# A change to a kernel

A Trainium2 kernel in raw Bass. Each change is traced through the code before it is run; then its result is given, and at the end why.

## The inputs

From the reference program:

~~~python
D_MODEL = 1024
BATCH = 1
SEQ = 512
DEPTH = 2
GRID_W = 64
NA_HEADS = 8
NA_HEAD_DIM = 64
NA_WIN_ROWS = 8
NA_WIN_COLS = 16
NA_W = NA_HEADS * NA_HEAD_DIM
RET_HEADS = 4
RET_QK_DIM = 128
RET_V_DIM = 256
RET_CHUNK = 128
RET_QK_W = RET_HEADS * RET_QK_DIM
RET_V_W = RET_HEADS * RET_V_DIM
ROPE_BASE = 10000.0
IN_SIZES = (NA_W, NA_W, NA_W, RET_QK_W, RET_QK_W, RET_V_W, RET_V_W, D_MODEL, D_MODEL)
IN_SPLITS = tuple(int(s) for s in np.cumsum(IN_SIZES)[:-1])
D_IN = int(sum(IN_SIZES))
D_FF = 2816
CONV_W = 3
PLE_DIM = 256
LN_EPS = 1e-5
GN_EPS = 1e-6
DEEPNORM_ALPHA = (2.0 * DEPTH) ** 0.25
DEEPNORM_BETA = (8.0 * DEPTH) ** -0.25
DEPTH_2 = 1
D_MIX = D_MODEL
D_POOL = D_MIX // 2
D_SSM = D_MIX - D_POOL
POOL_WINDOWS = (2, 4, 8, 16)
N_POOL_GROUPS = len(POOL_WINDOWS)
POOL_GROUP = D_POOL // N_POOL_GROUPS
SSM_GROUP = 16
N_SSM_GROUPS = D_SSM // SSM_GROUP
SSM_STATE = 64
D_FF_2 = -(-8 * D_MODEL // (3 * 256)) * 256
RMS_EPS = 1e-6
DT_MIN = 1e-3
DT_MAX = 1e-1
def setup_inputs(seed=0):
    out = dict(first_inputs(seed))
    for name, value in second_inputs(seed + 1).items():
        if name != "x":
            out[name + "_2"] = value
    return out
def setup_inputs(seed=0):
    import zlib
    import numpy as np
    out = dict(_drawn_inputs(seed))
    spreads = {}
    factors = {'na_rpb': 48.0,
     'ret_decay_b': 21.408,
     'w_branch_a': 5.518,
     'conv_b': 8.0,
     'norm_mix_2': 6.115,
     'pool_scale_2': 6.814,
     'lam_re_2': 64.0,
     'lam_im_2': 42.6,
     'log_dt_2': 43.52,
     'b_re_2': 60.344,
     'b_im_2': 60.392,
     'c_re_2': 59.288,
     'c_im_2': 59.08,
     'b_glu_2': 200.0,
     'norm_ffn_2': 16.581,
     'norm_final_2': 22.443,
     'ret_decay_f': 23.848,
     'ln1_b': 8.0,
     'ln2_b': 8.0}
    for name, (base, spread) in spreads.items():
        noise = np.random.default_rng([zlib.crc32(name.encode()), seed]).standard_normal(out[name].shape)
        drawn = base * np.exp(spread * noise) if base else spread * noise
        out[name] = __import__('jax').numpy.asarray(drawn.astype(out[name].dtype))
    for name, factor in factors.items():
        out[name] = (out[name] * factor).astype(out[name].dtype)
    return out
~~~

## The kernel

This version passes the check below. Parts that the changes do not touch are left out, as marked.

~~~python
import concourse.bass as bass
from concourse import mybir
from contextlib import ExitStack
F32 = mybir.dt.float32
F32R = mybir.dt.float32r
ALU = mybir.AluOpType
ACT = mybir.ActivationFunctionType
P = 128
T = 512
D = 1024
KT = D // P
DEPTH = 2
# ... lines 13 to 17 left out
FT = FF // P
PLE_T = 2
ALPHA = (2.0 * DEPTH) ** 0.25
# ... lines 21 to 42 left out
MIX = DEPTH
# ... lines 44 to 49 left out
N_UNITS = DEPTH * LAYER_U + MIX_U
# ... lines 51 to 74 left out
def build(nc, a, out):
    ctx = ExitStack()
    with ctx:
        at = [nc.sbuf_base]
        def place(name, shape, dt=F32, offset=None):
            size = 4
            for s in shape[1:]:
                size *= s
            if offset is None:
                offset, at[0] = at[0], at[0] + (size + 31) // 32 * 32
            return nc.alloc_sbuf_tensor_at(name, shape, dt, offset=offset)
        def sem(name):
            return ctx.enter_context(nc.semaphore(name))
# ... lines 88 to 93 left out
        z_at = at[0]
# ... lines 95 to 101 left out
        lnp = place("lnp", [P, DEPTH, 4, KT])
        convp = place("convp", [P, DEPTH, 4, 2 * FT])
        decay = place("decay", [P, 2, DEPTH * RET_H])
        decay_a = place("decay_a", [P, 2 * DEPTH * RET_H])
        decay_b = place("decay_b", [P, 2 * DEPTH * RET_H])
# ... lines 107 to 120 left out
        tmp_at = at[0]
        yb_hi = place("yb_hi", [P, KT, T], F32R)
        ya_hi = place("ya_hi", [P, 4, T], F32R)
        p_at = at[0]
        p_raw = place("p_raw", [P, PLE_T, T])
        p_hi = place("p_hi", [P, PLE_T, T], F32R, offset=a_at + 32768)
        p_lo = place("p_lo", [P, PLE_T, T], F32R, offset=a_at + 36864)
        s_t = place("s_t", [P, 8, 3 * P], offset=z_at)
        pr_hi = place("pr_hi", [P, 4, T], F32R, offset=z_at)
        pr_lo = place("pr_lo", [P, 4, T], F32R, offset=z_at + 8192)
        bias = place("bias", [P, 2, 3 * P], offset=z_at + 12288)
        na_q, na_k = (place(f"na_{n}", [P, T], F32R, offset=tmp_at + 2048 * i) for i, n in enumerate("qk"))
        r_v_lo = place("r_v_lo", [P, 4, RET_DV], F32R, offset=tmp_at)
        na_v = place("na_v", [P, CB, P], offset=tmp_at + 4096)
        r_q, r_k = (place(f"r_{n}", [P, T], offset=tmp_at + 6144 + 2048 * i) for i, n in enumerate("qk"))
        r_lo = [place(f"r_{n}_lo", [P, T], F32R, offset=tmp_at + 6144 + 2048 * i) for i, n in enumerate("qk")]
        r_tmp = place("r_tmp", [P, T], offset=tmp_at + 10240)
        na_lo = [place(f"na_{n}_lo", [P, T], F32R, offset=tmp_at + 12288 + 2048 * i) for i, n in enumerate("qk")]
        r_v = place("r_v", [P, 4, RET_DV], F32R, offset=tmp_at + 12288)
        r_hi = [place(f"r_{n}_hi", [P, T], F32R, offset=tmp_at + 16384 + 2048 * i) for i, n in enumerate("qk")]
        sg = place("sg", [P, 2, T], offset=tmp_at + 16384)
        pt = place("pt", [P, 2, 3 * P], offset=tmp_at + 20480)
        o_n = place("o_n", [P, 4, RET_DV], offset=tmp_at + 23552)
# ... lines 144 to 149 stand in the diff
        p_sig = [place(f"p_sig{i}", [P, T], offset=a_at + 18432 + 2048 * i) for i in range(4)]
        g_hi = place("g_hi", [P, FT, T], F32R, offset=a_at)
        g_lo = place("g_lo", [P, FT, T], F32R, offset=a_at + FT * T * 4)
        at[0] = max(at[0], a_at + 2 * FT * T * 4)
        z_sum_at = at[0]
        z_sum = place("z_sum", [P, T])
        rms_sb = place("rms_sb", [P, T], offset=z_sum_at)
        abar_at = at[0]
        abar = place("abar", [P, 2, SP_T, SN])
        t_s1 = place("t_s1", [P, 4, NB], offset=abar_at)
        st = place("st", [P, 10, ST])
        powers = place("powers", [P, N_POW, 2, ST])
        mpar = place("mpar", [P, MPAR])
        rms_eps = place("rms_eps", [P, 1])
        dt = place("dt", [P, 4, SP_T + ST])
        assert at[0] <= nc.sbuf_usable_end, (at[0], nc.sbuf_usable_end)
        eig = [place(f"eig{i}", [P, LAM], offset=a_at + 16384 + LAM * 4 * i) for i in range(8)]
        lam = place("lam", [P, 2, LAM], offset=a_at + 16384 + LAM * 32)
        int_at = a_at + 16384 + LAM * 40
        eig_tmp = place("eig_tmp", [P, LAM], offset=a_at + 16384 + LAM * 48)
        exp2 = place("exp2", [P, LAM], mybir.dt.int32, offset=int_at)
        exp2_dt = place("exp2_dt", [P, SP_T + ST], mybir.dt.int32, offset=int_at + LAM * 4)
        xh_at = z_at - 2 * KT * T * 4
# ... lines 173 to 210 left out
        lg_now = small[:, 40:42]
        gn_st = place("gn_st", [P, 4, 6])
        gn_mv = place("gn_mv", [P, 4, 2])
        assert at[0] <= nc.sbuf_usable_end, (at[0], nc.sbuf_usable_end)
        psum = ctx.enter_context(nc.psum_tensor("psum", [P, 8, T], F32))
        bank = [psum[:, i, :] for i in range(8)]
        U_BANK, S_BANK, T_BANK, Y_BANK, O_BANK = bank[0:2], bank[2:4], bank[4:6], bank[6], bank[7]
        V_BANKS = psum[:, 2:6, :]
        PLE_BANK = (*T_BANK, Y_BANK, O_BANK)
        landed = [sem(f"unit_landed{i}") for i in range(RING)]
        hi_done = sem("unit_hi_done")
        lo_done = sem("unit_lo_done")
        unit_used = sem("unit_used")
        mid_done = sem("mid_unit_result_done")
        bank_free = [sem(f"unit_bank_free{i}") for i in range(2)]
        params_in = sem("params_in")
        x_in = [sem(f"x_in{i}") for i in range(5)]
        consts_set = sem("consts_set")
        x_hi, x_lo = sem("x_hi"), sem("x_lo")
        decay_step = sem("decay_step")
        delta_in, masks_in, cos_sin_in = sem("delta_in"), sem("masks_in"), sem("cos_sin_in")
        pe_params_in, decay_in = sem("ident_and_pick_in"), sem("decay_in")
        bias_in = sem("bias_in")
# ... lines 234 to 240 stand in the diff
        masked, nmax_ready = sem("scores_masked"), sem("neg_max_ready")
        exp_done, inv_ready, p_ready = sem("exp_done"), sem("row_inverse"), sem("probs_ready")
        pt_done, pt_ready, pv_done = sem("probs_turned"), sem("probs_t_ready"), sem("pv_done")
        ya_ready = sem("ya_ready")
        rope_in, rope_sin, rope_cos, rope_ready = (sem(f"rope_{n}") for n in ("in", "sin", "cos", "ready"))
        o_done, gn_stat, gn_aggr = sem("ret_out_done"), sem("gn_stats"), sem("gn_aggr")
        std_ready, ginv_ready, o_norm = sem("gn_std"), sem("gn_inv"), sem("ret_out_normed")
        ot_done, ot_read = sem("ret_out_turned"), sem("yb_ready")
        sig_ready = sem("silu_sigmoid")
        br_hi, br_lo = sem("branch_in_hi"), sem("branch_in_lo")
        merged, merged_hi, merged_lo = sem("merged"), sem("merged_hi"), sem("merged_lo")
        z_ready, mean_done, centred = sem("z_ready"), sem("mean_done"), sem("centred")
        z_summed, sq_summed, square_mean = sem("z_summed"), sem("squares_summed"), sem("square_mean_done")
        squared, sq_used = sem("squared"), sem("square_used")
        rstd_spread = sem("rstd_spread")
        lstd, lrstd, normed = sem("ln_std"), sem("ln_rstd"), sem("ln_normed")
        x_ready = sem("x_ready")
        p_in, p_hi_s, p_lo_s = sem("p_in"), sem("p_hi_done"), sem("p_lo_done")
        ple_term, zpre = sem("ple_term"), sem("z_pre_ready")
        conv_mid, conv_left = sem("conv_centre"), sem("conv_left")
        gelu_done, glu_done = sem("gelu_done"), sem("glu_done")
        g_hi_s, g_lo_s = sem("g_hi_done"), sem("g_lo_done")
        out_done = sem("out_done")
# ... lines 264 to 290 left out
        def free_before(L, r, i=0):
            return L * (LAYER_R // 2) + i + r // 2 + 1
        def after_result(L, r, i=0):
            return bank_free[r % 2], free_before(L, r, i) + 1
        @block.sync
        def _(sp):
# ... lines 297 to 309 left out
            sp.dma_start(delta[:, :], a["delta"]).then_inc(delta_in, 16)
# ... lines 311 to 323 left out
            mix_u = DEPTH * LAYER_U
            with sp.Fori(1, (mix_u + MP_U0) // RING) as n:
# ... lines 326 to 341 left out
            with sp.Fori((mix_u + GU_U0 + 2) // RING, N_UNITS // RING) as n:
# ... lines 343 to 350 left out
        def _(pool):
# ... lines 352 to 533 left out
            for L in range(DEPTH):
                base = L * LAYER_U // RING
                with pool.Fori(base + (0 if L else 8), base + OUT0 // RING + 1) as n:
                    for s in range(RING):
                        low_part(n, s)
                if L:
                    pool.wait_ge(mean_done, 2 * L)
# ... lines 541 to 545 left out
                with pool.Fori(base + OUT0 // RING + 3, base + down_round) as n:
                    for s in range(RING):
                        low_part(n, s)
                pool.wait_ge(mean_done, 2 * L + 1)
# ... lines 550 to 557 left out
            mixer_round = DEPTH * LAYER_U // RING
# ... lines 559 to 621 left out
            with pool.Fori(mixer_round + 6, mixer_round + (MDOWN_U0 + 10) // RING) as n:
# ... lines 623 to 634 left out
        def _(pe):
# ... lines 636 to 647 left out
            def feature_unit(L, u, r, rhs, ui=0, ri=0):
                take_unit(L, u, ui)
                dst = take_bank(L, r, ri)
# ... lines 651 to 655 left out
            def first_units(L, u, r, x_done, ui=0, ri=0, parts=x_parts):
                lag = 2
                for k in range(KT + lag):
                    for i in range(2):
# ... lines 660 to 662 left out
                        if c == 0:
                            take_unit(L, u + i, ui)
                            take_bank(L, r + i, ri)
# ... lines 666 to 670 left out
            def token_units(L, u, r, half, ui=0, ri=0):
                take_unit(L, u + half, ui)
                for b in range(4):
                    if half == 0 and b % 2 == 0:
                        take_bank(L, r + b // 2, ri)
# ... lines 676 to 683 left out
            def attention(L, t):
                it = L * 4 + t
                ui, ri = t * 12, t * 6
                def take_score(n):
                    pe.wait_ge(s_free[n % 2], it * 6 + (n // 2 + 1))
                    return S_BANK[n % 2]
                def scores(hh, js):
                    for r in range(2):
                        pe.wait_ge(*after_result(L, r, ri))
# ... lines 693 to 700 left out
                def turn_v():
                    pe.wait_ge(*after_result(L, 2, ri))
# ... lines 703 to 730 left out
                first_units(L, 0, 0, L * 2 * KT, ui, ri)
                feature_unit(L, 2, 2, x_parts, ui, ri)
# ... lines 733 to 735 left out
                feature_unit(L, 3, 3, x_parts, ui, ri)
# ... lines 737 to 740 left out
                feature_unit(L, 4, 4, x_parts, ui, ri)
# ... lines 742 to 745 left out
                token_units(L, 5, 5, 0, ui, ri)
# ... lines 747 to 750 left out
                token_units(L, 5, 5, 1, ui, ri)
# ... lines 752 to 760 left out
                feature_unit(L, 7, 7, x_parts, ui, ri)
                pv(6)
                pv(7)
                feature_unit(L, 8, 8, x_parts, ui, ri)
                pe.wait_ge(pr_lo_s, it * 4 + 4)
                for r in (5, 6):
                    pe.wait_ge(*after_result(L, r, ri))
# ... lines 768 to 775 left out
                feature_unit(L, 9, 9, x_parts, ui, ri)
                feature_unit(L, 10, 10, x_parts, ui, ri)
# ... lines 778 to 783 left out
                feature_unit(L, 11, 11, x_parts, ui, ri)
            def branches(L, i):
                ui, ri = i * 8, i * 5
                it = L * 2 + i
                for g in range(2):
                    feature_unit(L, BR0 + g, BR_R0 + g, x_parts, ui, ri)
                pe.wait_ge(br_lo, L * 3 + 1)
                for m in range(4):
# ... lines 792 to 794 left out
                    dst = take_bank(L, BR_R0 + 2 + m, ri)
# ... lines 796 to 799 left out
                for m in range(4):
                    feature_unit(L, BR0 + 4 + m, BR_R0 + 6 + m, lambda k: (yb_hi[:, k, :], yb_lo[:, k, :]), ui, ri)
            def mean(n, ready):
# ... lines 803 to 805 left out
                pe.matmul(S_BANK[0][:, :], mean_w[:, :], z[:, KT - 1, :], start=False, stop=True).then_inc(mean_done, 1)
            def square_sum(tile, first, last):
                for i in range(4):
                    mm = pe.matmul(S_BANK[1][32 * i:32 * i + 32, 0:P], mean_w[:, 0:32], tile[:, i * P:(i + 1) * P], start=first, stop=last)
                return mm
            def mean_square(n, total, last):
# ... lines 812 to 815 left out
                square_sum(last, False, True).then_inc(square_mean, 1)
# ... lines 817 to 874 left out
            def down_layer(L):
                down(L, DOWN0, DOWN_R0, lambda k: (g_lo_s, L * FT + (k + 1)))
                mean(L * 2 + 1, after_result(L, DOWN_R0 + KT - 1))
                if L == DEPTH - 1:
# ... lines 879 to 884 left out
            def mixer():
# ... lines 886 to 980 left out
                with pe.Fori(0, FT // 2) as j:
# ... lines 982 to 989 left out
            for L in range(DEPTH):
                with pe.Fori(0, 4) as t:
                    attention(L, t)
                with pe.Fori(0, 2) as i:
# ... lines 994 to 996 left out
                with pe.Fori(0, FT // 2) as j:
# ... lines 998 to 1002 left out
        def _(act):
            def round_ahead(L, u, i=0):
# ... lines 1005 to 1008 left out
                act.activation(w_hi[s][:, :, :], stage[s][:, :, :], ACT.Copy).then_inc(hi_done, 1)
            def unit_result(L, u, i=0):
                act.wait_ge(unit_used, L * LAYER_U + i + (u + 2))
            def attention(L, t):
                it = L * 4 + t
                ui = t * 12
                def copy_out(u, dst):
                    unit_result(L, u, ui)
                    act.activation(dst, U_BANK[u % 2][:, :], ACT.Copy).then_inc(rope_in, 1)
                def copy_blocks(u, dst, scale, done):
                    unit_result(L, u, ui)
                    act.activation(dst.rearrange("p (b r c) -> p b r c", b=CB, r=ROWS), block_view(U_BANK[u % 2][:, :]),
                                   ACT.Copy, scale=scale).then_inc(done, 1)
                def ret_score_hi(m):
                    act.wait_ge(s_free[m % 2], it * 6 + (4 + m // 2 + 2))
                    act.activation(pr_hi[:, m, :], pr[m % 2][:, :], ACT.Copy).then_inc(pr_hi_s, 1)
                def exps(hh):
                    act.wait_ge(nmax_ready, it * 2 + (hh + 1))
                    for j in range(CB):
                        i = 4 * hh + j
                        bs = kblocks(j)
                        s = s_t[:, i, bs[0] * P:(bs[-1] + 1) * P]
                        act.activation(s, s, ACT.Exp, bias=row_nmax[:, i:i + 1], accum_out=row_sum[:, i:i + 1])\
                            .then_inc(exp_done, 1)
                def probs_t(i):
                    bs = kblocks(i % CB)
                    act.wait_ge(pt_done, it * 8 + (i + 1))
                    if i >= 2:
                        act.wait_ge(pv_done, it * 8 + (i - 1))
                    act.activation(pt[:, i % 2, bs[0] * P:(bs[-1] + 1) * P],
                                   T_BANK[i % 2][:, bs[0] * P:(bs[-1] + 1) * P], ACT.Copy).then_inc(pt_ready, 1)
                act.wait_ge(unit_used, L * LAYER_U + t * 12 + 1)
                act.dma_start(bias[:, :, :].rearrange("p h n -> p (h n)"),
                              a["bias"][bass.ds(it, 1)].rearrange("s p n -> p (s n)")).then_inc(bias_in, 16)
                round_ahead(L, 0, ui)
                copy_blocks(0, na_q[:, :], NA_DH ** -0.5, na_hi)
                round_ahead(L, 1, ui)
                copy_blocks(1, na_k[:, :], 1.0, na_hi)
# ... lines 1047 to 1052 stand in the diff
                exps(0)
                round_ahead(L, 3, ui)
                copy_out(3, r_q[:, :])
                probs_t(0)
                probs_t(1)
                exps(1)
                round_ahead(L, 4, ui)
                copy_out(4, r_k[:, :])
                probs_t(2)
                probs_t(3)
                round_ahead(L, 5, ui)
                for k, x in enumerate((r_q, r_k)):
                    act.wait_ge(rope_ready, it * 2 + (k + 1))
                    act.activation(r_hi[k][:, :], x[:, :], ACT.Copy).then_inc(rope_hi, 1)
                probs_t(4)
                probs_t(5)
                round_ahead(L, 6, ui)
                unit_result(L, 6, ui)
                for r in (5, 6):
                    act.activation(r_v[:, 2 * (r - 5):2 * (r - 4), :].rearrange("p n c -> p (n c)"), U_BANK[r % 2][:, :], ACT.Copy)\
                        .then_inc(rv_hi, 1)
                probs_t(6)
                probs_t(7)
                for m in range(4):
                    ret_score_hi(m)
                for f in range(2):
# ... lines 1079 to 1081 left out
                    if f == 0:
                        act.wait_ge(pv_done, it * 8 + 8)
                        act.activation(ya[:, bass.ds(t, 1), :].rearrange("p s (r b c) -> p (s r) b c", r=ROWS, b=CB),
                                       Y_BANK[:, :].rearrange("p (b r c) -> p r b c", b=CB, r=ROWS), ACT.Copy)\
                            .then_inc(ya_ready, 1)
                round_ahead(L, 9, ui)
                act.wait_ge(gn_aggr, it * 4 + 4)
                act.activation(gn_std, gn_mv[:, :, 1], ACT.Sqrt, bias=gn_eps[:, :]).then_inc(std_ready, 1)
                for g in range(3):
                    if g:
                        round_ahead(L, 9 + g, ui)
                    unit_result(L, 9 + g, ui)
                    act.activation(gates[:, bass.ds(t * 3 + g, 1), :].rearrange("p s n -> p (s n)"),
                                   U_BANK[(9 + g) % 2][:, :], ACT.Sigmoid).then_inc(bank_free[(9 + g) % 2], 1)
            def branches(L, i):
                ui = i * 8
                it = L * 2 + i
                for g in range(2):
                    round_ahead(L, BR0 + g, ui)
                    unit_result(L, BR0 + g, ui)
                    act.activation(gates[:, bass.ds(i * 2 + (12 + g), 1), :].rearrange("p s n -> p (s n)"),
                                   U_BANK[g][:, :], ACT.Sigmoid).then_inc(bank_free[g], 1)
                for u in range(2, 4):
                    round_ahead(L, BR0 + u, ui)
                for m in range(4):
                    round_ahead(L, BR0 + 4 + m, ui)
                    act.wait_ge(merged, it * 4 + (m + 1))
                    act.activation(merged_p[:, bass.ds(i * 4 + m, 1), :].rearrange("p s n -> p (s n)"),
                                   m_tmp[m % 2][:, :], ACT.Copy).then_inc(merged_hi, 1)
            def split_branch_inputs(L):
                act.wait_ge(ya_ready, L * 4 + 4)
                act.wait_ge(ot_read, L * 8 + 10)
                act.activation(ya_hi[:, :, :], ya[:, :, :], ACT.Copy).then_inc(br_hi, 1)
                for h in range(2):
                    act.activation(yb_hi[:, 4 * h:4 * h + 4, :], yb[:, 4 * h:4 * h + 4, :], ACT.Copy).then_inc(br_hi, 1)
            def sqrt_table():
                act.activation(warm[:, :], ln_eps[:, :], ACT.Sqrt)
# ... lines 1119 to 1124 stand in the diff
                        act.wait_ge(sq_used, n * KT + (k - 3))
                    act.activation(sq[k % 4][:, :], z[:, k, :], ACT.Square).then_inc(squared, 1)
                if to_mixer:
                    act.dma_start(w_b[:, BT - 1, :, :, :], a["w_b"]).then_inc(wb_in, 16)
                    act.dma_start(w_pool[:], a["w_pool"]).then_inc(wp_in, 16)
                    round_ahead(MIX, MIN_U0)
                act.wait_ge(sq_used, n * KT + KT)
                act.activation(rstd[:, 0:P], S_BANK[1][:, 0:P], ACT.Sqrt, bias=ln_eps[:, :]).then_inc(lstd, 1)
                def mixer_high(k):
                    act.wait_ge(x_ready, n * KT + (k + 1))
                    act.activation(xm_hi[:, k, :], z[:, k, :], ACT.Copy, scale=mpar[:, NORM_C + k:NORM_C + k + 1]).then_inc(x_hi, 1)
                for k in range(KT):
                    b = lnp[:, bass.ds(L, 1), 2 * which + 1, k]
                    act.wait_ge(normed, n * KT + (k + 1))
                    if not to_mixer:
                        act.activation(xh[:, k, :], p_sig[k % 4][:, :], ACT.Identity, bias=b).then_inc(x_hi, 1)
                    act.activation(z[:, k, :], p_sig[k % 4][:, :], ACT.Identity, bias=b).then_inc(x_ready, 1)
                    if to_mixer and k:
                        mixer_high(k - 1)
                if to_mixer:
                    mixer_high(KT - 1)
                act.wait_ge(x_ready, n * KT + KT)
            def ple(L):
# ... lines 1148 to 1155 left out
            def up(L, j):
                it = L * FT + j * 2
                for c in range(2):
# ... lines 1159 to 1169 left out
                    act.activation(g_hi[:, bass.ds(j * 2 + c, 1), :].rearrange("p s n -> p (s n)"), conv_b[c][:, :],
                                   ACT.Copy).then_inc(g_hi_s, 1)
            def rms_split(n, tiles):
                for k in range(KT):
                    act.wait_ge(normed, (n - 1) * KT + (k + 1))
                    act.activation(xh[:, k, :], tiles[k % 4][:, :], ACT.Copy).then_inc(x_hi, 1)
# ... lines 1176 to 1184 left out
            def mixer():
# ... lines 1186 to 1188 left out
                def b_apart(j):
# ... lines 1190 to 1193 left out
                    for h in range(2):
                        act.activation(w_b2[:, j, :, :, h, :].rearrange("p c q n -> p (c q) n"),
                                       w_b[:, j, :, :, :].rearrange("p c q n -> p (c q) n"), ACT.Copy,
                                       scale=mpar[:, HALF_C + h:HALF_C + h + 1]).then_inc(wb_apart, 1)
                def raw_out(m):
                    unit_result(MIX, MIN_U0 + m)
                    act.activation(u_all[:, m - SP_T, :], U_BANK[m % 2][:, :], ACT.Copy).then_inc(bank_free[m % 2], 1)
                def pool_out(g):
                    scale = mpar[:, POOLS_C + g:POOLS_C + g + 1]
                    act.wait_ge(pool_done, g + 1)
                    act.activation(mix_hi[:, g, :], U_BANK[g % 2][:, :], ACT.Copy, scale=scale).then_inc(mix_hi_s, 1)
                    act.activation(u_all[:, g, :], U_BANK[g % 2][:, :], ACT.Copy, scale=scale).then_inc(bank_free[g % 2], 1)
                def gelu_high(q):
# ... lines 1207 to 1212 left out
                    act.activation(yg_hi[:, q, :], y, ACT.Copy).then_inc(yg_hi_s, 1)
# ... lines 1214 to 1223 left out
                for h in range(4):
                    act.activation(k_conv[:, :, :, h * 2 * SCH:(h + 1) * 2 * SCH].rearrange("p q k n -> p (q k) n"),
                                   T_BANK[0][:, 0:SP_T * BT * 2 * SCH].rearrange("p (a n) -> p a n", n=2 * SCH), ACT.Copy,
# ... lines 1227 to 1252 left out
                for m in range(SP_T):
                    act.wait_ge(y_ssm, m + 1)
                    act.activation(mix_hi[:, SP_T + m, :], u_all[:, SP_T + m, :], ACT.Copy).then_inc(mix_hi_s, 1)
# ... lines 1256 to 1263 left out
                with act.Fori(0, FT // 2) as j:
                    for c in range(2):
# ... lines 1266 to 1271 left out
                        act.activation(g_hi[:, bass.ds(j * 2 + c, 1), :].rearrange("p s n -> p (s n)"), hidden[c][:, :],
                                       ACT.Copy).then_inc(gu_hi, 1)
# ... lines 1274 to 1286 left out
            act.activation(warm[:, :], ln_eps[:, :], ACT.Copy)
            def first_high(n):
                act.wait_ge(landed[n], 16)
                act.activation(w_hi[n][:, :, :], stage[n][:, :, :], ACT.Copy).then_inc(hi_done, 1)
            first_high(0)
            for k in range(KT):
                if k < 2 or k % 2 == 0:
                    act.wait_ge(x_in[k if k < 2 else 1 + k // 2], 16)
                act.activation(xh[:, k, :], z[:, k, :], ACT.Copy).then_inc(x_hi, 1)
# ... lines 1296 to 1305 left out
            for L in range(DEPTH):
# ... lines 1307 to 1309 left out
                with act.Fori(0, 4) as t:
                    attention(L, t)
                split_branch_inputs(L)
                act.dma_start(p_raw[:, :, :], a["p"][bass.ds(L, 1)].rearrange("s p k n -> p (s k) n")).then_inc(p_in, 16)
                with act.Fori(0, 2) as i:
                    branches(L, i)
                sqrt_table()
                for k in range(KT):
                    round_ahead(L, OUT0 + k)
                    if k == 0:
                        act.wait_ge(p_in, L * 16 + 16)
                        act.activation(p_hi[:, :, :], p_raw[:, :, :], ACT.Copy).then_inc(p_hi_s, 1)
                norm(L, 0)
                ple(L)
                with act.Fori(0, FT // 2) as j:
                    up(L, j)
                sqrt_table()
                if L == DEPTH - 1:
                    act.dma_start(c_st[:], a["c_st"]).then_inc(c_in, 16)
                else:
                    act.wait_ge(g_lo_s, (L + 1) * FT)
                    act.dma_start(delta[:, :], a["delta"]).then_inc(delta_in, 16)
                    act.dma_start(masks[:, :, :], a["masks"]).then_inc(masks_in, 16)
                    act.dma_start(rope[:, :, :], a["rope"]).then_inc(cos_sin_in, 16)
                for k in range(DOWN_U):
                    round_ahead(L, DOWN0 + k)
                    if L == DEPTH - 1 and k == DOWN_U - 4:
                        act.wait_ge(phase_c, LEVELS + 1)
                        act.wait_ge(phase_s, LEVELS + 1)
                        act.dma_start(b_st[:], a["b_st"]).then_inc(b_in, 16)
                norm(L, 1)
            mixer()
        @block.vector
# ... lines 1343 to 1359 stand in the diff
                        i, bs = 4 * hh + j, kblocks(j)
                        cols = slice(bs[0] * P, (bs[-1] + 1) * P)
                        dve.wait_ge(score_done, it * 12 + (i + 1))
                        dve.tensor_tensor(s_t[:, i, cols], S_BANK[i % 2][:, cols], bias[:, hh, cols], ALU.add)\
                            .then_inc(s_free[i % 2], 1)
                    def mask_row_max(j):
                        i, bs = 4 * hh + j, kblocks(j)
                        cols = slice(bs[0] * P, (bs[-1] + 1) * P)
                        dve.wait_ge(*after_score(i))
                        stand(dve, dve_passed)
                        dve.tensor_tensor_reduce(s_t[:, i, cols], s_t[:, i, cols], masks[:, mask_of(j), cols], 1.0, -3.0e38,
                                                 ALU.add, ALU.max, row_max[:, i:i + 1]).then_inc(masked, 1)
                    add_bias(0)
                    for j in range(1, CB):
                        add_bias(j)
                        mask_row_max(j - 1)
                    mask_row_max(CB - 1)
                    dve.wait_ge(masked, it * 8 + (4 * hh + 4))
                    dve.tensor_scalar(row_nmax[:, 4 * hh:4 * hh + 4], row_max[:, 4 * hh:4 * hh + 4], -1.0, None, ALU.mult)\
                        .then_inc(nmax_ready, 1)
                def normalise(hh):
                    dve.wait_ge(exp_done, it * 8 + (4 * hh + 4))
                    dve.reciprocal(row_inv[:, 4 * hh:4 * hh + 4], row_sum[:, 4 * hh:4 * hh + 4]).then_inc(inv_ready, 1)
# ... lines 1383 to 1388 left out
                def rotate(k, x):
# ... lines 1390 to 1396 left out
                    dve.wait_ge(bank_free[r % 2], free_before(L, r, ri) + 1)
# ... lines 1398 to 1429 left out
                def decay_scores(m):
                    dve.wait_ge(score_done, it * 12 + (9 + m))
                    dve.scalar_tensor_tensor(out=pr[m % 2][:, :], in0=S_BANK[m % 2][:, :], scalar=RET_DK ** -0.5,
                                             in1=d_tab[:, (3 - m) * P:(7 - m) * P], op0=ALU.mult, op1=ALU.mult)\
                        .then_inc(s_free[m % 2], 1)
# ... lines 1435 to 1446 left out
                decay_scores(3)
                decayed_low(2)
                decayed_low(3)
                for f in range(2):
                    dve.wait_ge(sig_ready, it * 2 + (f + 1))
                    dve.tensor_tensor(sg[:, f, :], U_BANK[(7 + f) % 2][:, :], sg[:, f, :], ALU.mult)\
                        .then_inc(bank_free[(7 + f) % 2], 1)
                def o_tile(n):
                    return (O_BANK if n < 2 else Y_BANK)[:, (n % 2) * RET_DV:(n % 2 + 1) * RET_DV]
                for n in range(4):
                    dve.wait_ge(o_done, it * 4 + (2 * (n // 2) + 2))
                    dve.bn_stats(gn_st[:, n, :], o_tile(n)).then_inc(gn_stat, 1)
                dve.wait_ge(gn_stat, it * 4 + 4)
                stand(dve, dve_passed)
                for n in range(4):
                    dve.bn_aggr(gn_mv[:, n, :], gn_st[:, n, :]).then_inc(gn_aggr, 1)
                dve.wait_ge(std_ready, it + 1)
                dve.reciprocal(gn_inv, gn_std).then_inc(ginv_ready, 1)
                dve.wait_ge(ginv_ready, it + 1)
                for n in range(4):
                    dve.tensor_scalar(o_n[:, n, :], o_tile(n), gn_mv[:, n, 0:1], gn_inv[:, n:n + 1], ALU.subtract, ALU.mult)\
                        .then_inc(o_norm, 1)
                for f in range(2):
# ... lines 1470 to 1475 stand in the diff
                for h in range(2):
                    dve.wait_ge(br_hi, L * 3 + (2 + h))
                    q = slice(4 * h, 4 * h + 4)
                    dve.tensor_tensor(yb_lo[:, q, :], yb[:, q, :], yb_hi[:, q, :].bitcast(F32), ALU.subtract).then_inc(br_lo, 1)
            def branches(L, i):
                ui, ri = i * 8, i * 5
                it = L * 2 + i
                g_a = lambda m: gates[:, bass.ds(i * 4 + m, 1), :].rearrange("p s n -> p (s n)")
                g_b = lambda m: gates[:, bass.ds(i * 4 + (8 + m), 1), :].rearrange("p s n -> p (s n)")
                for m in range(4):
                    r = BR_R0 + 2 + m
                    if m % 2:
                        unit_result(L, BR0 + 2 + m // 2, ui)
                    else:
                        dve.wait_ge(mid_done, L * LAYER_M + i * 2 + (BR_M0 + m // 2 + 1))
                    dve.tensor_tensor(g_a(m), U_BANK[r % 2][:, :], g_a(m), ALU.mult).then_inc(bank_free[r % 2], 1)
                for m in range(4):
                    r = BR_R0 + 6 + m
                    unit_result(L, BR0 + 4 + m, ui)
                    dve.tensor_tensor(g_b(m), U_BANK[r % 2][:, :], g_b(m), ALU.mult).then_inc(bank_free[r % 2], 1)
                    dve.wait_ge(bank_free[r % 2], free_before(L, r, ri) + 1)
                    dve.tensor_tensor(m_tmp[m % 2][:, :], g_a(m), g_b(m), ALU.add).then_inc(merged, 1)
                    dve.wait_ge(merged_hi, it * 4 + (m + 1))
# ... lines 1499 to 1513 left out
            def norm(L, which):
                n = L * 2 + which
                to_mixer = n == DEPTH * 2 - 1
                dve.wait_ge(mean_done, n + 1)
# ... lines 1518 to 1522 left out
                def low(k):
                    dve.wait_ge(x_hi, n * KT + (KT + k + 1))
                    if to_mixer:
                        dve.scalar_tensor_tensor(out=xm_lo[:, k, :], in0=z[:, k, :], scalar=mpar[:, NORM_C + k:NORM_C + k + 1],
                                                 in1=xm_hi[:, k, :].bitcast(F32), op0=ALU.mult, op1=ALU.subtract).then_inc(x_lo, 1)
                    else:
                        dve.scalar_tensor_tensor(out=xl[:, k, :], in0=p_sig[k % 4][:, :], scalar=lnp[:, bass.ds(L, 1), 2 * which + 1, k],
                                                 in1=xh[:, k, :].bitcast(F32), op0=ALU.add, op1=ALU.subtract).then_inc(x_lo, 1)
                lag = 2 if to_mixer else 1
                for k in range(KT + lag):
                    if k < KT:
                        if k >= 4:
                            dve.wait_ge(x_ready, n * KT + (k - 3))
                            if not to_mixer:
                                dve.wait_ge(x_lo, n * KT + (KT + k - 3))
                        dve.scalar_tensor_tensor(out=p_sig[k % 4][:, :], in0=z[:, k, :], scalar=lnp[:, bass.ds(L, 1), 2 * which, k],
# ... lines 1539 to 1565 left out
                        ch = bass.ds(j * 2 + (half * FT + c), 1)
                        tap = lambda w: convp[:, bass.ds(L, 1), w, ch].rearrange("p l c -> p (l c)")
                        ps, y = U_BANK[half], buf[c]
                        dve.wait_ge(conv_mid, it * 2 + (n + 1))
                        dve.scalar_tensor_tensor(out=y[:, 1:T], in0=ps[:, 0:T - 1], scalar=tap(0), in1=y[:, 1:T],
                                                 op0=ALU.mult, op1=ALU.add).then_inc(conv_left, 1)
                        dve.wait_ge(conv_left, it * 2 + (n + 1))
                        dve.scalar_tensor_tensor(out=y[:, 0:T - 1], in0=ps[:, 1:T], scalar=tap(2), in1=y[:, 0:T - 1],
                                                 op0=ALU.mult, op1=ALU.add).then_inc(bank_free[half], 1)
                    dve.wait_ge(gelu_done, it + (c + 1))
                    dve.wait_ge(bank_free[1], free_before(L, UP_R0 + 2 * c + 1, j * 2) + 1)
                    dve.tensor_tensor(conv_b[c][:, :], conv_a[c][:, :], conv_b[c][:, :], ALU.mult).then_inc(glu_done, 1)
                    dve.wait_ge(g_hi_s, it + (c + 1))
                    g = bass.ds(j * 2 + c, 1)
                    dve.tensor_tensor(g_lo[:, g, :].rearrange("p s n -> p (s n)"), conv_b[c][:, :],
                                      g_hi[:, g, :].rearrange("p s n -> p (s n)").bitcast(F32), ALU.subtract).then_inc(g_lo_s, 1)
            def residual_down(L):
                done = 0
                for m in range(KT):
                    last = (m + 1) * FT - 1
                    if last % UT == UT - 1:
                        unit_result(L, DOWN0 + last // UT)
                    else:
# ... lines 1589 to 1594 stand in the diff
                        c_power(2 * m - 2)
                        c_power(2 * m - 1)
                    if L == DEPTH - 1 and m == 3:
                        phase_first()
                        for l in range(LEVELS - 2):
                            phase_level(l)
                    if L == DEPTH - 1 and m in (4, 5):
                        phase_level(LEVELS - 6 + m)
            def rms(n, which, rs, tiles):
                dve.wait_ge(lstd, n + 1)
                dve.reciprocal(rs[:, 0:P], rs[:, 0:P]).then_inc(lrstd, 1)
                dve.wait_ge(rstd_spread, n + 1)
                def low(k):
                    dve.wait_ge(x_hi, n * KT + (k + 1))
                    dve.tensor_tensor(xl[:, k, :], tiles[k % 4][:, :], xh[:, k, :].bitcast(F32), ALU.subtract).then_inc(x_lo, 1)
                for k in range(KT):
                    g = mpar[:, NORM_C + which * KT + k:NORM_C + which * KT + k + 1]
                    dst = out_t[:, k, :] if tiles is None else tiles[k % 4][:, :]
                    if tiles is not None and k >= 4:
                        dve.wait_ge(x_lo, n * KT + (k - 3))
                    dve.scalar_tensor_tensor(out=dst, in0=z[:, k, :], scalar=g, in1=S_BANK[0][:, :],
                                             op0=ALU.mult, op1=ALU.mult).then_inc(normed, 1)
                    if tiles is not None and k >= 1:
# ... lines 1618 to 1712 left out
            def mixer():
# ... lines 1714 to 1779 left out
                with dve.Fori(0, FT // 2) as j:
# ... lines 1781 to 1789 left out
                for m in range(KT):
                    last = (m + 1) * FT - 1
                    if last % UT == UT - 1:
                        unit_result(MIX, MDOWN_U0 + last // UT)
# ... lines 1794 to 1796 left out
                    dve.tensor_tensor(z[:, m, :], z[:, m, :], U_BANK[m % 2][:, :], ALU.add).then_inc(bank_free[m % 2], 1)
                rms(n0 + 2, 2, rstd_3, None)
            for b in range(2):
                dve.sem_inc(s_free[b], 1)
            dve.sem_inc(ot_read, 2)
            dve.sem_inc(o_norm, 4)
            dve.memset(ln_eps[:, :], LN_EPS).then_inc(consts_set, 1)
            dve.memset(warm[:, :], 0.0).then_inc(consts_set, 1)
            dve.memset(mean_w[:, :], 1.0 / D).then_inc(consts_set, 1)
            dve.memset(gn_eps[:, :], GN_EPS).then_inc(consts_set, 1)
            dve.memset(rms_eps[:, :], RMS_EPS).then_inc(rms_set, 1)
            def first_low(n):
                dve.wait_ge(hi_done, n + 1)
                dve.tensor_tensor(w_lo[n][:, :, :], stage[n][:, :, :], w_hi[n][:, :, :].bitcast(F32), ALU.subtract).then_inc(lo_done, 1)
            first_low(0)
            for k in range(KT):
                if k == 1:
                    first_low(1)
                dve.wait_ge(x_hi, k + 1)
                dve.tensor_tensor(xl[:, k, :], z[:, k, :], xh[:, k, :].bitcast(F32), ALU.subtract).then_inc(x_lo, 1)
            dve.wait_ge(decay_step, 3)
            flat = decay[:, :, :].rearrange("p d n -> p (d n)")
            dve.tensor_scalar(decay_b[:, :], flat, 0.0, None, ALU.min).then_inc(decay_step, 1)
            dve.wait_ge(decay_step, 4)
# ... lines 1821 to 1830 stand in the diff
                dve.wait_ge(mpar_in, 16)
                residual_out(L)
                norm(L, 0)
                ple(L)
                with dve.Fori(0, FT // 2) as j:
                    up(L, j)
                residual_down(L)
                norm(L, 1)
            mixer()
def weight_tiles(w):
    import numpy as np
    k, m = w.shape
    return np.ascontiguousarray(w.reshape(k // P, P, m // P, P).transpose(0, 2, 1, 3))
def layer_stream(inp, i):
    w_in, w_a, w_b, w_o, w_up, w_dn, w_pg, w_pp = (
        weight_tiles(inp[n][i]) for n in
        ("w_in", "w_branch_a", "w_branch_b", "w_out", "w_up", "w_down", "w_ple_gate", "w_ple_proj"))
    col = lambda w, m: [w[k, m] for k in range(w.shape[0])]
    q_na, k_na, v_na, q_r, k_r, v_r, g_r, gate = 0, 4, 8, 12, 16, 20, 28, 36
    out = []
    for t in range(4):
        for m in (q_na + t, k_na + t, v_na + t, q_r + t, k_r + t):
            out += col(w_in, m)
# ... lines 1854 to 1896 left out
def layout(inp):
# ... lines 1898 to 1901 left out
    for i in range(DEPTH):
# ... lines 1903 to 1906 left out
    a["p"] = np.ascontiguousarray(inp["p"][:, 0].transpose(0, 2, 1).reshape(DEPTH, PLE_T, P, T).transpose(0, 2, 1, 3))
# ... lines 1908 to 1910 left out
    a["decay"] = np.ascontiguousarray(np.broadcast_to(rates[None], (P, 2, DEPTH * RET_H)))
# ... lines 1912 to 1916 left out
    a["bias"] = np.ascontiguousarray(spread.reshape(DEPTH, 4, 2, P, 3 * P).transpose(0, 1, 3, 2, 4)).reshape(DEPTH * 4, P, 6 * P)
# ... lines 1918 to 1973 left out
~~~

## The check

Each version is built for the chip and then run in the instruction-level simulator with its race detector on. The run must end, and the outputs must be finite and agree with the reference within bounds. A version can fail by a data race, a semaphore race, a deadlock, NaN or inf, wrong values, a read of memory that it has not written, or a refusal by the build. The simulator fills memory that was never written with NaN and refuses most reads of bytes that still belong to an earlier tile. The race detector takes semaphore waits and drains, with what follows from them, as order. Queue order serves between TensorE's matmuls and transposes, except in the row-tile case below; on another engine it does not order a compute instruction's write after an earlier compute instruction's read, whatever the distance. It also counts as data races, when nothing orders them, two engines on one PSUM bank and 32-partition quadrant, reads included; two matmuls from different row tiles of one tiling mode into one bank and quadrant; and two Pool instructions in which different Q7 cores both read or both write the same 16 partitions, the cores being counted from each operand's start partition. A wait on an engine's compute instruction covers its earlier compute instructions. Most reads of SBUF or PSUM bytes last written under another tensor's name are refused, padding included.

## Change 1, to the kernel above

~~~diff
--- before.py
+++ after.py
@@ -144,6 +144,8 @@
         pr = [place(f"pr{i}", [P, T], offset=tmp_at + 23552 + 2048 * i) for i in range(2)]
         d_tmp = place("d_tmp", [P, 7 * P], offset=tmp_at + 23552)
         d_tab = place("d_tab", [P, 7 * P])
+        d_next = place("d_next", [P, 7 * P], offset=z_at - 4096)
+        d_next_tmp = place("d_next_tmp", [P, 7 * P], offset=z_at - 8192)
         m_tmp = [place(f"m_tmp{i}", [P, T], offset=z_at + 2048 * i) for i in range(2)]
         sq = [place(f"sq{i}", [P, T], offset=a_at + 8192 + 2048 * i) for i in range(4)]
         rstd = place("rstd", [P, T], offset=a_at + 16384)
@@ -234,7 +236,7 @@
         na_hi, rope_hi, rope_lo, rv_hi = sem("na_qk_hi"), sem("rope_hi"), sem("rope_lo"), sem("ret_v_hi")
         pr_hi_s, pr_lo_s = sem("ret_scores_hi"), sem("ret_scores_lo")
         vt_done, v_ready = sem("v_turned"), sem("v_ready")
-        dterm_copy = sem("decay_rates_copied")
+        dterm_copy, dtab_moved = sem("decay_rates_copied"), sem("decay_table_moved")
         dterm, dtab_ready = sem("decay_terms"), sem("decay_table_ready")
         score_done = sem("score_done")
         s_free = [sem(f"score_bank_free{i}") for i in range(2)]
@@ -1047,6 +1049,7 @@
                 round_ahead(L, 2, ui)
                 copy_blocks(2, r_tmp[:, :], 1.0, bank_free[0])
                 act.wait_ge(dterm, it * 3 + 3)
+                act.wait_ge(dtab_moved, L)
                 act.activation(d_tab[:, :], d_tab[:, :], ACT.Exp).then_inc(dtab_ready, 1)
                 act.wait_ge(vt_done, it + 1)
                 act.activation(na_v[:, :, :].rearrange("p b n -> p (b n)"), O_BANK[:, :], ACT.Copy).then_inc(v_ready, 1)
@@ -1119,6 +1122,10 @@
             def norm(L, which):
                 n = L * 2 + which
                 to_mixer = n == DEPTH * 2 - 1
+                if which and not to_mixer:
+                    act.wait_ge(dterm, (L * 4 + 4) * 3 + 3)
+                    act.wait_ge(mean_done, n + 1)
+                    act.activation(d_tab[:, :], d_next[:, :], ACT.Copy).then_inc(dtab_moved, 1)
                 for k in range(KT):
                     act.wait_ge(centred, n * KT + (k + 1))
                     if k >= 4:
@@ -1343,17 +1350,18 @@
         def _(dve):
             def unit_result(L, u, i=0):
                 dve.wait_ge(unit_used, L * LAYER_U + i + (u + 2))
-            def attention(L, t):
-                it = L * 4 + t
-                ui, ri = t * 12, t * 6
-                def after_score(n):
-                    return s_free[n % 2], it * 6 + (n // 2 + 2)
+            def decay_table(it, d_tab, d_tmp):
                 dve.tensor_copy(lg_now, decay[:, :, bass.ds(it, 1)].rearrange("p d s -> p (d s)")).then_inc(dterm_copy, 1)
                 dve.wait_ge(dterm_copy, it + 1)
                 dve.tensor_scalar(d_tmp[:, :], delta[:, :], 0.0, lg_now[:, 1:2], ALU.min, ALU.mult).then_inc(dterm, 1)
                 dve.tensor_scalar(d_tab[:, :], delta[:, :], 0.0, lg_now[:, 0:1], ALU.max, ALU.mult).then_inc(dterm, 1)
                 dve.wait_ge(dterm, it * 3 + 2)
                 dve.tensor_tensor(d_tab[:, :], d_tab[:, :], d_tmp[:, :], ALU.subtract).then_inc(dterm, 1)
+            def attention(L, t, last=False):
+                it = L * 4 + t
+                ui, ri = t * 12, t * 6
+                def after_score(n):
+                    return s_free[n % 2], it * 6 + (n // 2 + 2)
                 def mask_scores(hh):
                     dve.wait_ge(bias_in, it * 16 + 16)
                     def add_bias(j):
@@ -1470,6 +1478,8 @@
                     dve.wait_ge(ot_done, it * 2 + (f + 1))
                     dve.tensor_tensor(yb[:, bass.ds(t * 2 + f, 1), :].rearrange("p s n -> p (s n)"), T_BANK[f][:, :],
                                       sg[:, f, :], ALU.mult).then_inc(ot_read, 1)
+                if not last:
+                    decay_table(it + 1, d_tab, d_tmp)
             def split_branch_inputs(L):
                 dve.wait_ge(br_hi, L * 3 + 1)
                 dve.tensor_tensor(ya_lo[:, :, :], ya[:, :, :], ya_hi[:, :, :].bitcast(F32), ALU.subtract).then_inc(br_lo, 1)
@@ -1589,6 +1599,9 @@
                         done += 1
                         dve.wait_ge(mid_done, L * LAYER_M + (DOWN_M0 + done))
                     dve.tensor_tensor(z[:, m, :], z[:, m, :], U_BANK[m % 2][:, :], ALU.add).then_inc(bank_free[m % 2], 1)
+                    if L < DEPTH - 1 and m == 1:
+                        dve.wait_ge(delta_in, L * 16 + 32)
+                        decay_table(L * 4 + 4, d_next, d_next_tmp)
                     if L == DEPTH - 1 and m == 0:
                         c_first()
                     if L == DEPTH - 1 and m in (1, 2):
@@ -1821,10 +1834,13 @@
             dve.tensor_tensor(flat, decay_b[:, :], decay_a[:, :], ALU.subtract).then_inc(decay_step, 1)
             dve.wait_ge(decay_step, 5)
             for L in range(DEPTH):
-                dve.wait_ge(delta_in, L * 16 + 16)
                 stand(dve, dve_passed)
-                with dve.Fori(0, 4) as t:
+                if L == 0:
+                    dve.wait_ge(delta_in, 16)
+                    decay_table(0, d_tab, d_tmp)
+                with dve.Fori(0, 3) as t:
                     attention(L, t)
+                attention(L, 3, last=True)
                 split_branch_inputs(L)
                 with dve.Fori(0, 2) as i:
                     branches(L, i)
~~~

### Trace

1. Hunks in the diff's order.
 - `d_next` at `z_at - 4096` and `d_next_tmp` at `z_at - 8192`, each 7·128·4 = 3584 bytes, with no growth of `at[0]`.
 - New semaphore `dtab_moved`.
 - ACT `attention`: `act.wait_ge(dtab_moved, L)` before the Exp of `d_tab`.
 - ACT `norm(0, 1)`: waits on `dterm` and `mean_done`, then copies `d_next` to `d_tab`.
 - DVE: the table code becomes `decay_table(it, d_tab, d_tmp)`. It is called at the end of `attention` unless `last`, in `residual_down` at L=0, m=1, and once before layer 0.
 - DVE layer loop: `delta_in` is waited for only at L=0. `Fori(0, 3)` is followed by a separate `attention(L, 3, last=True)`.

2. Counts of `dterm`. Each table adds 3 and waits for `it * 3 + 2`. Table 0 gives 3; trips t=0, 1, 2 build tables 1, 2, 3 and give 6, 9, 12. The peeled t=3 adds nothing. Table 4 in `residual_down(0)` gives 15; layer 1 then gives 18, 21, 24. ACT waits `it * 3 + 3`: 3 at it=0, 9 at it=2, 12 at it=3, 15 at it=4, 24 at it=7. `dterm_copy` goes 1 to 8 against `it + 1`. Every table is built exactly once, in order, by one engine, so no wait can be met by an increment from elsewhere.

3. Does the move within a layer change an order? The call is the last thing of trip t, where the old code had it as the first thing of trip t+1. The DVE stream between is the same, apart from the loop edge. `d_tmp` (tmp_at+23552 to 27136) shares bytes with `o_n` and `pr`. The last printed wait before it is `dve.wait_ge(ot_done, it * 2 + (f + 1))` with f=1, so the PE has turned `o_n`; PE waits `pr_lo_s` at `it * 4 + 4` on its way there, which covers the reads of `pr`. `d_tab` was last read by `decay_scores(3)`, before `decayed_low` and `pr_lo_s`, on the same chain. The new Exp waits for the third `dterm`. This closes.

4. Does `d_tmp` run into `p_raw` or `ya_hi`, which start at tmp_at+24576 and tmp_at+16384? ACT fills them after all four trips. With `last=True` at t=3 no table is written there, so the layer's end never has a live `d_tmp`.

5. The peeled trip has an int t=3: `it` is 3 or 7, `bass.ds(6 + f, 1)` takes ints, as `bass.ds(L, 1)` does elsewhere, and `free_before(L, r, 18)` is an int. ACT and PE keep `Fori(0, 4)`, and the counts they wait for are the same formulas. `stand` is a left-out helper; its calls in `attention` are unchanged, and the one before the loop still stands there, now ahead of the `delta_in` wait at L=0.

6. Whose bytes does `d_next` take? `xh_at = z_at - 2 * KT * T * 4` is z_at−32768. That fits `xh` then `xl` of 16384 bytes each directly below `z`; the placing lines are left out. On that reading `d_next_tmp` is in `xl` tiles 4 and 5, `d_next` in 6 and 7. The two end at z_at−4608 and z_at−512 and do not meet. Is `xl` dead at that point? Its last readers before that point are the PE's `x_parts` units, the last of them in the up phase. DVE at m=0 and m=1 waits `unit_result(L, DOWN0 + ...)` or `mid_done`, which the PE raises in the down phase. The Trainium skill's PSUM page states that matmuls start and complete in program order, so all up matmuls are finished. The earlier DVE writes of `xl` were awaited by the PE before it read them. The writes of table 4 are therefore ordered.

7. Who overwrites `d_next` afterwards? `norm(0, 1)` calls `low(k)`, which writes `xl[:, k, :]` after `dve.wait_ge(x_hi, n * KT + (KT + k + 1))`. That `x_hi` comes from ACT after the copy of `d_next`, and a wait on an ACT compute instruction covers its earlier compute instructions. DVE's own read of `d_next_tmp` is also covered: ACT waited for `dterm` 15, which the subtract raises, and DVE then waits on ACT. Both tensors are written in full before being read, under their own names, and `xl` is rewritten whole-tile before PE reads it again.

8. Input `delta` for table 4. `dve.wait_ge(delta_in, L * 16 + 32)` is 32: 16 from sync and 16 from ACT's reload. ACT issues the reload after `act.wait_ge(g_lo_s, (L + 1) * FT)`, a count reached by DVE's last `up` trip, before `residual_down`. No cycle arises: ACT's DMA needs nothing from the down phase. Can `delta` lie in `xl` or `z`? It is read in every attention trip but the peeled one, while `xl` feeds the matmuls and the `z` bytes are scratch, and the reload precedes the norm that rewrites both, so it must be disjoint. Tables 5 to 7 read `delta` later on the same DVE, behind the same wait. `lg_now` is rewritten after table 3's wait for `dterm` 11, so both its readers had finished.

9. The copy into `d_tab`. From tmp_at: `yb_hi` 16384, `ya_hi` 8192, `p_raw` 4096, so `d_tab` starts at tmp_at+28672 and may lie under `g_hi` or `g_lo`. Could the down matmuls still be reading there? `act.wait_ge(mean_done, n + 1)` is 2, raised by the PE's mean after the down phase, so they have finished. The earlier writes of `g_hi` and `g_lo` are ordered through the PE. Does `norm` then overwrite it? `sq`, `rstd` and `p_sig` end at a_at+26624, below tmp_at+28672 provided tmp_at is not below a_at; that line is left out, but `at[0] = max(at[0], a_at + 2 * FT * T * 4)` suggests a_at lies earlier. `z_sum` is placed beyond the whole region.

10. Could the new ACT waits stall? Both `dterm` 15 and `mean_done` 2 come after the whole set of ACT's `round_ahead` calls, which precede `norm`. DVE frees the down banks itself, and PE's mean waits for those frees, not for ACT. ACT then proceeds to the squares. `dtab_moved` is 0 in layer 0 and the wait is for 0; in layer 1 it is 1, raised once by ACT's copy, and the wait for it also orders the copy before the in-place Exp.

11. Values. At it=4 `d_tab` holds the same exponents as before, copied at fp32 (a Copy without scale), and Exp follows. DVE's next write to `d_tab`, table 5, follows its use of the Exp result. The operands are SBUF fp32, legal for ACT and DVE.

12. Weighing. The riskiest access is table 4 in the dead `xl` bytes. The PE result waits close it on the one side, and `x_hi` after ACT's copy on the other. What remains is the unseen placement of `xh`/`xl` and of `a_at`, for which the printed offsets are consistent. The forecast is a pass.

Verdict before the run: it passes the check (chance of passing: 87 in 100).

### Result

The version passed the check.

## Why change 1 passed

A near version read memory that it had not written, or went out of bounds:

~~~text
RuntimeError: Attempt to read data for sbuf tensor d_tab_117 (id: 74) accessed memory that's potentially conflicting with
  - g_lo_130 (line 85, 
~~~

From that version to this one (the hunks that bear on the fault; 4 others are left out):

~~~diff
--- before.py
+++ after.py
@@ -145,4 +145,6 @@
         d_tmp = place("d_tmp", [P, 7 * P], offset=tmp_at + 23552)
         d_tab = place("d_tab", [P, 7 * P])
+        d_next = place("d_next", [P, 7 * P], offset=z_at - 4096)
+        d_next_tmp = place("d_next_tmp", [P, 7 * P], offset=z_at - 8192)
         m_tmp = [place(f"m_tmp{i}", [P, T], offset=z_at + 2048 * i) for i in range(2)]
         sq = [place(f"sq{i}", [P, T], offset=a_at + 8192 + 2048 * i) for i in range(4)]
@@ -1048,4 +1050,5 @@
                 copy_blocks(2, r_tmp[:, :], 1.0, bank_free[0])
                 act.wait_ge(dterm, it * 3 + 3)
+                act.wait_ge(dtab_moved, L)
                 act.activation(d_tab[:, :], d_tab[:, :], ACT.Exp).then_inc(dtab_ready, 1)
                 act.wait_ge(vt_done, it + 1)
@@ -1122,4 +1123,8 @@
                 n = L * 2 + which
                 to_mixer = n == DEPTH * 2 - 1
+                if which and not to_mixer:
+                    act.wait_ge(dterm, (L * 4 + 4) * 3 + 3)
+                    act.wait_ge(mean_done, n + 1)
+                    act.activation(d_tab[:, :], d_next[:, :], ACT.Copy).then_inc(dtab_moved, 1)
                 for k in range(KT):
                     act.wait_ge(centred, n * KT + (k + 1))
@@ -1595,4 +1600,7 @@
                         dve.wait_ge(mid_done, L * LAYER_M + (DOWN_M0 + done))
                     dve.tensor_tensor(z[:, m, :], z[:, m, :], U_BANK[m % 2][:, :], ALU.add).then_inc(bank_free[m % 2], 1)
+                    if L < DEPTH - 1 and m == 1:
+                        dve.wait_ge(delta_in, L * 16 + 32)
+                        decay_table(L * 4 + 4, d_next, d_next_tmp)
                     if L == DEPTH - 1 and m == 0:
                         c_first()
@@ -1827,12 +1835,11 @@
             dve.wait_ge(decay_step, 5)
             for L in range(DEPTH):
-                dve.wait_ge(delta_in, L * 16 + 16)
                 stand(dve, dve_passed)
                 if L == 0:
-                    decay_table(0)
-                with dve.Fori(0, 4 if L < DEPTH - 1 else 3) as t:
+                    dve.wait_ge(delta_in, 16)
+                    decay_table(0, d_tab, d_tmp)
+                with dve.Fori(0, 3) as t:
                     attention(L, t)
-                if L == DEPTH - 1:
-                    attention(L, 3, last=True)
+                attention(L, 3, last=True)
                 split_branch_inputs(L)
                 with dve.Fori(0, 2) as i:
~~~

The change builds layer 1's first decay table ahead of time, while layer 0 is still running, and the danger is where that table waits. `d_tab` shares bytes with `g_lo`, which the up phase fills. The near version's DVE ran `with dve.Fori(0, 4 if L < DEPTH - 1 else 3) as t:`, so layer 0's trip t=3 called `decay_table(it + 1)` and left table 4 in `d_tab`. The up phase then wrote `g_lo` over it. The refused read of `d_tab` is likely layer 1's first `act.activation(d_tab[:, :], d_tab[:, :], ACT.Exp)`; the message names the two tensors, not the instruction.

Here `attention(L, 3, last=True)` builds no table. Table 4 comes in `residual_down` at m=1, as `decay_table(L * 4 + 4, d_next, d_next_tmp)`, below `z_at`. It enters `d_tab` only by `act.activation(d_tab[:, :], d_next[:, :], ACT.Copy)`, after `act.wait_ge(mean_done, n + 1)`: the down matmuls have then read `g_lo`, and `d_tab` is written whole under its own name. `act.wait_ge(dtab_moved, L)` holds the Exp for that copy.

The deciding rule is the check's, as in the message: most reads of bytes last written under another tensor's name are refused.

On a chip. No chip run of this version is shown, and a pass in the simulator leaves that open.

The trace in hindsight. The forecast was right. Step 9 decided it, with step 7 for the life of `d_next`. Step 6 rested on the left-out placement of `xh` and `xl`; step 9 on that of `a_at`; step 8 inferred that `delta` is disjoint.

The near message settles step 9's doubt. `d_tab` meets `g_lo`, which starts at a_at + 22·2048 = a_at+45056 (22 tiles from the printed `D_FF`). With 3584 bytes, `d_tab` starts above a_at+41472, clear of `p_sig`, which ends at a_at+26624. The pass is consistent with the placements assumed in steps 6 and 8 but does not print them.

To carry over. When a table is built earlier than its use, list every tensor placed over its bytes and written between the build and the read. If one is, check that a staging buffer is dead from the build to the copy back and that the copy back waits for the overlapping tensor's last reader.
